# A change to a kernel

A Trainium2 kernel in raw Bass. Each change is traced through the code before it is run; then its result is given, and at the end why.

## The inputs

From the reference program:

~~~python
D_MODEL = 1024
BATCH = 1
SEQ = 2048
DEPTH = 2
CHUNK = 64
HEAD_DIM = 64
RMS_EPS = 1e-6
ATTN_SCALE = HEAD_DIM ** -0.5
A_HEADS = 4
A_V_DIM = 2 * HEAD_DIM
A_QK = A_HEADS * 2 * HEAD_DIM
A_WIDTH = A_HEADS * A_V_DIM
A_Q_BLOCK = 128
B_HEADS = 8
B_KV_HEADS = 2
B_GROUP = B_HEADS // B_KV_HEADS
B_WIDTH = B_HEADS * HEAD_DIM
B_KV = B_KV_HEADS * HEAD_DIM
WINDOW = 128
WINDOW_CHUNKS = WINDOW // CHUNK
T5_BUCKETS = 32
T5_MAX_DIST = 128
C_HEADS = 16
C_WIDTH = C_HEADS * HEAD_DIM
C_LEFT_CHUNKS = 8
C_BAND = (C_LEFT_CHUNKS + 1) * CHUNK
C_REL_CLIP = 128
EVEN_SIZES = (A_QK, A_QK, A_WIDTH, A_WIDTH, B_WIDTH, B_KV, B_KV, B_WIDTH)
EVEN_IN = 2 * A_QK + 2 * A_WIDTH + 2 * B_WIDTH + 2 * B_KV
EVEN_OUT = A_WIDTH + B_WIDTH
ODD_IN = 4 * C_WIDTH
N_EVEN = (DEPTH + 1) // 2
N_ODD = DEPTH // 2
kernel_name = 'chunk_causal_hybrid_diffattn_swa_chunkattn'
_drawn_inputs = setup_inputs
def setup_inputs(seed: int = 0) -> dict:
    key = jax.random.key(seed)
    ks = jax.random.split(key, 12)
    def nrm(k, shape, scale):
        return jax.random.normal(k, shape, jnp.float32) * scale
    return {
        'x': nrm(ks[0], (BATCH, SEQ, D_MODEL), 1.0),
        'norm_g': 1.0 + nrm(ks[1], (DEPTH, D_MODEL), 0.02),
        'final_g': 1.0 + nrm(ks[2], (D_MODEL,), 0.02),
        't5_table': nrm(ks[3], (T5_BUCKETS, A_HEADS + B_HEADS), 0.2),
        'w_in_even': nrm(ks[4], (N_EVEN, D_MODEL, EVEN_IN), D_MODEL ** -0.5),
        'w_out_even': nrm(ks[5], (N_EVEN, EVEN_OUT, D_MODEL), EVEN_OUT ** -0.5),
        'lam_params': nrm(ks[6], (N_EVEN, 4, HEAD_DIM), 0.1),
        'subln_g': 1.0 + nrm(ks[7], (N_EVEN, A_V_DIM), 0.02),
        'sinks': nrm(ks[8], (N_EVEN, B_HEADS), 0.5),
        'w_in_odd': nrm(ks[9], (N_ODD, D_MODEL, ODD_IN), D_MODEL ** -0.5),
        'w_out_odd': nrm(ks[10], (N_ODD, C_WIDTH, D_MODEL), C_WIDTH ** -0.5),
        'c_rel_bias': nrm(ks[11], (N_ODD, C_HEADS, 2 * C_REL_CLIP + 1), 0.2),
    }
def setup_inputs(seed=0):
    import zlib
    import numpy as np
    out = dict(_drawn_inputs(seed))
    spreads = {}
    factors = {'norm_g': 4.019, 'final_g': 7.758, 'subln_g': 8.0, 'sinks': 64.0, 'c_rel_bias': 7.612}
    for name, (base, spread) in spreads.items():
        noise = np.random.default_rng([zlib.crc32(name.encode()), seed]).standard_normal(out[name].shape)
        drawn = base * np.exp(spread * noise) if base else spread * noise
        out[name] = jnp.asarray(drawn.astype(out[name].dtype))
    for name, factor in factors.items():
        out[name] = (out[name] * factor).astype(out[name].dtype)
    return out
~~~

## The kernel

This version passes the check below. Parts that the changes do not touch are left out, as marked.

~~~python
from contextlib import ExitStack
import concourse.bass as bass
from concourse import mybir
F32 = mybir.dt.float32
F32R = mybir.dt.float32r
ALU = mybir.AluOpType
ACT = mybir.ActivationFunctionType
AX = mybir.AxisListType
P = 128
SEQ, D = 2048, 1024
KC = D // P
TILES = SEQ // P
BLK = 512
NBLK = SEQ // BLK
TPB = BLK // P
HD = 64
EPS = 1e-6
SCALE = HD ** -0.5
A_HEADS, B_HEADS, B_GROUP, C_HEADS = 4, 8, 4, 16
# ... lines 20 to 25 left out
REL = 383
# ... lines 27 to 51 left out
class Stage:
    def __init__(self, nc, ctx, name, before=None):
        self.nc, self.ctx, self.name, self.before = nc, ctx, name, before
# ... lines 55 to 58 left out
    def sb(self, name, shape, dt=F32):
        return self.ctx.enter_context(self.nc.sbuf_tensor(f"{self.name}_{name}", shape, dt))
    def ps(self, name, shape):
        return self.ctx.enter_context(self.nc.psum_tensor(f"{self.name}_{name}", shape, F32))
    def sem(self, name):
        self.semaphores.append(self.ctx.enter_context(self.nc.semaphore(f"{self.name}_{name}")))
# ... lines 65 to 67 left out
def project(nc, before, name, keep, x_dram, g_dram, w_dram, w_loaded, blocks, slabs, scr, held, ahead, src=None, ready=None):
    with ExitStack() as ctx:
        st = Stage(nc, ctx, name, before)
        norm = g_dram is not None
        HK, HT = KC // 2, BLK
# ... lines 73 to 129 left out
        QUADS = ((0, 0), (1, 1), (1, 0), (0, 1))
        def tile_of(b):
            q, side = divmod(b, 2)
            p, q = divmod(q, PAIRS)
# ... lines 134 to 197 left out
        def block_of(n):
            e, quad = divmod(n, 4)
            p, s = divmod(e, N)
            rows, cols = QUADS[quad]
            return blocks[2 * slabs[s] + cols], p * 2 * HT + rows * HT
# ... lines 203 to 220 left out
        block = ctx.enter_context(nc.Block())
# ... lines 222 to 327 left out
        def _(sp):
# ... lines 329 to 369 left out
            def spread_row(r):
                sp.wait_ge(rows_stored, 48)
                one = scr[("row_a", "row_b", "row_c")[r]][0:1, 0:1]
                heads = (A_HEADS, B_HEADS, C_HEADS)[r]
                rows = bass.AP(tensor=one.tensor, offset=one.offset, ap=[[REL, heads], [0, P], [1, REL]])
                sp.dma_start(scr[("skew_a", "skew_b", "skew_c")[r]][:, :, 0:REL], rows).then_inc(rows_spread, 16)
# ... lines 376 to 404 left out
            for e in range(G):
                p, s = divmod(e, N)
# ... lines 407 to 430 left out
        def _(act):
# ... lines 432 to 444 left out
            def high(q, o):
# ... lines 446 to 448 left out
                nc.scalar.activation(a_hi[o][:, :, tokens_of(q)], bank_of(q, o)[:, :, :], ACT.Copy).then_inc(cast, 1)
# ... lines 450 to 455 left out
            def cast_weights(e, k):
# ... lines 457 to 463 left out
                nc.scalar.activation(w_hi[:, k, :, :], w_source(e, k), ACT.Copy).then_inc(w_cast, 1)
            def leave(n):
# ... lines 466 to 473 left out
                if kind == "v":
                    act.wait_ge(v_turned, v_index[n] + 1)
                    nc.scalar.activation(hi_out[:, buf, :].bitcast(F32), turned[v_index[n] % 2][:, :, :].rearrange("p t c -> p (t c)"), ACT.Copy).then_inc(act_done, 1)
                    return
                act.wait_ge(taken, taken_at(n))
                if kind == "qk":
                    nc.scalar.activation(hi_out[:, buf, :], full_out[:, buf, :], ACT.Copy, scale=factor).then_inc(act_done, 1)
# ... lines 481 to 498 left out
            nc.scalar.activation(first_sum[:, :], acc[0][:, :], ACT.Copy).then_inc(copied, 1)
# ... lines 500 to 516 left out
            for e in range(1, G):
                p, s = divmod(e, N)
# ... lines 519 to 523 left out
                nc.scalar.activation(first_sum[:, :], acc[4 * e % 6][:, :], ACT.Copy).then_inc(copied, 1)
# ... lines 525 to 587 left out
        def _(dve):
# ... lines 589 to 685 left out
            def fill_row(row, tab, heads, part):
                runs = t5_runs()
                cut = (len(runs) + 1) // 2
                for start, length, b in (runs[:cut], runs[cut:])[part]:
                    last = nc.vector.tensor_copy(row[:, start:start + length], tab[:, b:b + 1].to_broadcast([heads, length]))
# ... lines 691 to 769 left out
            for e in range(1, G):
                p, s = divmod(e, N)
# ... lines 772 to 854 left out
        def _(pe):
# ... lines 856 to 909 left out
            def product(e, k):
                p, s = divmod(e, N)
# ... lines 912 to 976 left out
class FirstAhead:
    LOADED = 16 * 6
    SPARED = 16 * 12
    def __init__(self, nc, ctx, scr, low):
        self.scr, self.low = scr, low
        self.loaded = ctx.enter_context(nc.semaphore("first_ahead"))
    def load(self, eng, part, row, rows, slots):
        cols = slice(0, BLK)
        source = self.scr[part][row:row + 2 * HD, cols].rearrange("(m p) t -> p m t", p=HD)
        eng.dma_start(self.low[rows, slots, cols].bitcast(F32), source).then_inc(self.loaded, 16)
    def keys(self, eng):
        for part, rows in (("qh", slice(0, HD)), ("ql", slice(HD, P))):
            self.load(eng, part, A_W, rows, slice(0, 2))
# ... lines 990 to 995 left out
class BandAhead:
    COLS = 3 * NEAR
    LOADED = 16 * 4
    def __init__(self, nc, ctx, scr, whole):
        self.scr, self.whole = scr, whole
        self.loaded = ctx.enter_context(nc.semaphore("band_ahead"))
# ... lines 1002 to 1007 left out
def skewed(rows, first, heads):
    one = rows[first:first + 1, 0:1, P - 1:P]
    return bass.AP(tensor=one.tensor, offset=one.offset, ap=[[ROW - 1, P], [P * ROW, heads], [1, NEAR]])
def diff_attn(nc, before, keep, scr, ssq, share, after, ahead):
    with ExitStack() as ctx:
        st = Stage(nc, ctx, "a", before)
# ... lines 1014 to 1019 left out
        PART = 2 * BLK
# ... lines 1021 to 1027 left out
        out_t = st.sb("out_t", [P, 2, BLK])
# ... lines 1029 to 1037 left out
        turned = st.ps("turned", [P, 2, BLK])
        o_ps = [st.ps(f"o{i}", [P, P]) for i in range(2)]
# ... lines 1040 to 1044 left out
        stored = st.sems("stored", 2)
# ... lines 1046 to 1068 left out
        block = ctx.enter_context(nc.Block())
        def load_map(eng, h, m, n):
            cols = slice(n * BLK, (n + 1) * BLK)
# ... lines 1072 to 1079 left out
        def _(sp):
            def load(h):
                b = h % 2
                for n in range(NBLK):
                    cols = slice(n * BLK, (n + 1) * BLK)
# ... lines 1085 to 1092 left out
            for n in range(G // TPB):
                h, r = divmod(n, NBLK)
                sp.wait_ge(out_left, n + 1)
                sp.dma_start(scr["ot"][h * P:(h + 1) * P, r * BLK:(r + 1) * BLK], out_t[:, n % 2, :]).then_inc(stored[n % 2], 16)
# ... lines 1097 to 1102 left out
            for b in range(2):
                sp.wait_ge(stored[b], 16 * (G // TPB // 2))
# ... lines 1105 to 1119 left out
        def _(pe):
# ... lines 1121 to 1139 left out
            def by_halves(source, t, cols):
                for r in range(2):
                    rows = slice(r * HD, (r + 1) * HD)
                    last = nc.tensor.transpose(turned[:, r, t * HD:(t + 1) * HD], source[rows, cols], keep["ident"][rows, rows])
# ... lines 1144 to 1166 left out
            def pv(g, k):
# ... lines 1168 to 1176 left out
                for t in range(at, at + tiles):
                    last = nc.tensor.matmul(o_ps[g % 2][:, :], prob_t[:, g % 2, t * P:(t + 1) * P], v_sb[h % 2][:, t, :], start=t == 0, stop=t == i)
# ... lines 1179 to 1195 left out
        def _(dve):
# ... lines 1197 to 1228 left out
            def output(g):
# ... lines 1230 to 1233 left out
                nc.vector.tensor_scalar(out[:, g % SLOTS, :], o_ps[g % 2][:, :], inv_sum[:, g % 8, 0:1], None, ALU.mult).then_inc(out_done, 1)
# ... lines 1235 to 1248 left out
        def _(act):
# ... lines 1250 to 1255 left out
            def leave(g, k):
# ... lines 1257 to 1262 left out
                nc.scalar.activation(prob_t[:, g % 2, at * P:(at + tiles) * P].rearrange("p (t r q) -> p t r q", r=2, q=HD), turned[:, :, 0:tiles * HD].rearrange("p r (t q) -> p t r q", q=HD), ACT.Copy).then_inc(prob_t_done, 1)
            def out_leaves(n):
                act.wait_ge(out_turned, n + 1)
                if n >= 2:
                    act.wait_ge(stored[n % 2], 16 * (n // 2))
                nc.scalar.activation(out_t[:, n % 2, :].rearrange("p (t r q) -> p t r q", r=2, q=HD),
                                     turned[:, :, 0:TPB * HD].rearrange("p r (t q) -> p t r q", q=HD), ACT.Copy, scale=keep["sub_g"][:, 0:1]).then_inc(out_left, 1)
# ... lines 1270 to 1276 left out
            act.dma_start(v_sb[0][:, 0:TPB, :], scr["v0_a"][0:BLK, 0:P].rearrange("(t p) c -> p t c", p=P)).then_inc(head_loaded[0][0], 16)
# ... lines 1278 to 1294 left out
class SmallReady:
    def __init__(self, nc, ctx, keep, scr, share):
        self.nc, self.keep, self.scr, self.share = nc, keep, scr, share
        self.v_flat = ctx.enter_context(nc.sbuf_tensor("ready_v", [P, SEQ], F32))
        self.v_sb = self.v_flat[:, :].rearrange("p (h t d) -> p h t d", h=2, d=HD)
        self.bias = ctx.enter_context(nc.sbuf_tensor("ready_bias", [P, B_HEADS, NEAR], F32))
        self.loaded, self.keys_loaded, self.bias_loaded, self.masked = (
            ctx.enter_context(nc.semaphore(f"ready_{x}")) for x in ("loaded", "keys_loaded", "bias_loaded", "masked"))
# ... lines 1303 to 1317 left out
    def fill_bias(self, pool):
        nc, bias, masked = self.nc, self.bias, self.masked
        pool.dma_start(bias[:, :, 0:NEAR], skewed(self.scr["skew_b"], 0, B_HEADS)).then_inc(self.bias_loaded, 16)
        pool.wait_ge(self.bias_loaded, 16)
        nc.gpsimd.memset(bias[0:HD, :, NEAR - HD:NEAR], MASKED).then_inc(masked, 1)
        pool.wait_ge(masked, 1)
        nc.gpsimd.memset(bias[0:HD, :, 0:HD], MASKED).then_inc(masked, 1)
        pool.wait_ge(masked, 2)
        nc.gpsimd.memset(bias[HD:P, :, 0:P], MASKED).then_inc(masked, 1)
        pool.wait_ge(masked, 3)
class SecondReady:
    def __init__(self, nc, ctx, w_dram, w_loaded):
        self.x = ctx.enter_context(nc.sbuf_tensor("ready_x", [P, 2, D], F32, side="right"))
        self.w = ctx.enter_context(nc.sbuf_tensor("ready_w", [P, KC * SLAB], F32, side="right"))
        self.x_loaded = [ctx.enter_context(nc.semaphore(f"ready_x{i}")) for i in range(4)]
        self.w_v, self.w_loaded = w_dram.rearrange("(c p) n -> p c n", p=P), w_loaded
    def load_tiles(self, sp, tiles):
        for b, t in enumerate((TPB, 0)):
            sp.dma_start(self.x[:, b, :], tiles[t]).then_inc(self.x_loaded[b], 16)
    def load_weights(self, pool):
        pool.dma_start(self.w[:, :].rearrange("p (c n) -> p c n", c=KC), self.w_v[:, :, 0:SLAB]).then_inc(self.w_loaded, 16)
class OutputReady:
    def __init__(self, nc, ctx, name, scr, heads, blocks):
        def sb(what, shape):
            return ctx.enter_context(nc.sbuf_tensor(f"{name}_{what}", shape, F32, side="right"))
        self.nc, self.heads, self.earlier = nc, heads, KC - heads // 2
        self.o, self.g = ([blocks[2 * b + x].bitcast(F32).rearrange("p a (c t) -> p (a c) t", t=BLK) for b in range(2)] for x in (0, 1))
        self.wide = sb("wide", [P, 2, KC, P])
        self.sums, self.inv_sums = sb("sums", [P, heads, TILES]), sb("inv_sums", [P, heads, TILES])
        self.inverted, self.widened = (ctx.enter_context(nc.semaphore(f"{name}_{x}")) for x in ("inverted", "widened"))
        self.tile_loaded = [ctx.enter_context(nc.semaphore(f"{name}_tile_loaded{i}")) for i in range(TPB)]
        self.stored = [ctx.enter_context(nc.semaphore(f"{name}_stored{i}")) for i in range(2)]
        self.ot, self.gt = (scr[x].rearrange("(c p) t -> p c t", p=P) for x in ("ot", "gt"))
    def load(self, sp):
        for i in range(TPB):
            for buf, part in ((self.o[0], self.ot), (self.g[0], self.gt)):
                sp.dma_start(buf[:, :, i * P:(i + 1) * P], part[:, :, i * P:(i + 1) * P]).then_inc(self.tile_loaded[i], 16)
    def widen(self, t, rms):
        nc, n = self.nc, self.earlier
        if n:
            nc.gpsimd.tensor_copy(self.wide[:, t % 2, 0:n, :], rms[:, :, t:t + 1].to_broadcast([P, n, P])).then_inc(self.widened, 1)
        nc.gpsimd.tensor_copy(self.wide[:, t % 2, n:KC, :].rearrange("p c (h d) -> p (c h) d", d=HD),
                              self.inv_sums[:, :, t:t + 1].to_broadcast([P, self.heads, HD])).then_inc(self.widened, 1)
def band_attn(nc, before, name, keep, scr, heads, back, q_row, k_row, v_dram, skew, o_row, w_dram, w_loaded, w_hi, w_lo, post, share, ahead):
    with ExitStack() as ctx:
        st = Stage(nc, ctx, name, before)
        q_sb = [[share[4 * b + x] for x in range(2)] for b in range(2)]
        k_sb = [[share[4 * b + 2 + x] for x in range(2)] for b in range(2)]
        v_sb = st.sb("v", [P, 2, 2, TILES, HD])
        sums = post.sums
        WIDE = (back + 1) * P
        MAIN = 4
        bias = st.sb("bias", [P, 4, WIDE])
        prob = st.sb("prob", [P, 4, WIDE])
        prob_t = st.sb("prob_t", [P, 2, back + 1, 2, P])
        o_out = st.sb("o_out", [P, 2, BLK])
        neg_max = st.sb("neg_max", [P, 4])
        logits = [st.ps(f"logits{i}", [P, 2 * BLK]) for i in range(2)]
        END = BLK + NEAR
        turned = st.ps("turned", [P, 2, BLK])
        turned_far = st.ps("turned_far", [P, BLK])
        o_ps = st.ps("o", [P, BLK])
        HALVES = 2
# ... lines 1381 to 1387 left out
        qk_done, max_done, exp_done, pv_done, o_done = (
            st.sem(x) for x in ("qk_done", "max_done", "exp_done", "pv_done", "o_done"))
        pair_turned, far_begun, main_copied, far_copied = (st.sem(x) for x in ("pair_turned", "far_begun", "main_copied", "far_copied"))
        stored = post.stored
# ... lines 1392 to 1395 left out
        HP = heads // 2
        PAIRS = HP * TILES
        GROUP = 4
        STORES = TILES // GROUP
# ... lines 1400 to 1406 left out
        fars = [sum(width(e) > MAIN for e in range(s)) for s in range(PAIRS + 1)]
        block = ctx.enter_context(nc.Block())
        def values(hp, tiles):
            return v_dram[2 * hp:2 * hp + 2].rearrange("h p t d -> p h t d")[:, :, tiles, :]
        def first_piece(eng, n, x):
            cols = slice(*FIRST[n])
            part = scr[("qh", "ql")[x]]
            if FIRST[n][1] > ahead.COLS:
                eng.dma_start(q_sb[0][x][:, cols].bitcast(F32), part[q_row:q_row + P, cols]).then_inc(first_loaded[n], 16)
                eng.dma_start(k_sb[0][x][:, cols].bitcast(F32), part[k_row:k_row + P, cols]).then_inc(first_loaded[n], 16)
            if x == 0:
                tiles = slice(FIRST[n][0] // P, FIRST[n][1] // P)
                eng.dma_start(v_sb[:, 0, :, tiles, :], values(0, tiles)).then_inc(first_loaded[n], 16)
        def load_qk(eng, hp, n):
            b, cols, loaded = hp % 2, slice(n * HALF, (n + 1) * HALF), pair_loaded[hp % 2][n]
            for x, part in enumerate((scr["qh"], scr["ql"])):
                eng.dma_start(q_sb[b][x][:, cols].bitcast(F32), part[q_row + hp * P:q_row + (hp + 1) * P, cols]).then_inc(loaded, 16)
                eng.dma_start(k_sb[b][x][:, cols].bitcast(F32), part[k_row + hp * P:k_row + (hp + 1) * P, cols]).then_inc(loaded, 16)
        def load_v(eng, hp, n):
            tiles = slice(n * HALF // P, (n + 1) * HALF // P)
            eng.dma_start(v_sb[:, hp % 2, :, tiles, :], values(hp, tiles)).then_inc(v_loaded[hp % 2][n], 16)
        @block.sync
        def _(sp):
            for n in range(len(FIRST)):
                first_piece(sp, n, 0)
            for n in range(HALVES):
                load_qk(sp, 1, n)
                load_v(sp, 1, n)
            def store(hp, r):
                n = STORES * hp + r
                sp.wait_ge(o_done, n + 1)
                rows = slice(o_row + hp * P, o_row + (hp + 1) * P)
                sp.dma_start(scr["ot"][rows, r * BLK:(r + 1) * BLK], o_out[:, n % 2, :]).then_inc(stored[n % 2], 16)
            for hp in range(HP):
                for r in range(STORES):
                    store(hp, r)
                    if r == 0 and 1 <= hp < HP - 1:
                        sp.wait_ge(qk_done, TILES * hp)
                        for n in range(HALVES):
                            load_qk(sp, hp + 1, n)
                        sp.wait_ge(pv_done, TILES * hp)
                        for n in range(HALVES):
                            load_v(sp, hp + 1, n)
                    if r == 0 and hp == HP - 1:
                        sp.wait_ge(stored[0], 16 * (STORES // 2 * hp + 1))
                        sp.wait_ge(stored[1], 16 * (STORES // 2 * hp))
                        sp.wait_ge(qk_done, TILES * hp)
                        post.load(sp)
        @block.gpsimd
        def _(pool):
            masks = [0]
            def mask(ins):
                masks[0] += 1
                ins.then_inc(bias_masked, 1)
                pool.wait_ge(bias_masked, masks[0])
            def load_bias(hp):
                if hp >= 2:
                    pool.wait_ge(max_done, 2 * TILES * (hp - 1))
                two = slice(2 * (hp % 2), 2 * (hp % 2) + 2)
                pool.dma_start(bias[:, two, WIDE - NEAR:WIDE], skewed(skew, 2 * hp, 2)).then_inc(bias_loaded[hp % 2], 16)
            def finish_bias(hp):
                pool.wait_ge(bias_loaded[hp % 2], 16 * (hp // 2 + 1))
                two = slice(2 * (hp % 2), 2 * (hp % 2) + 2)
                nc.gpsimd.memset(bias[0:HD, two, WIDE - HD:WIDE], MASKED).then_inc(bias_set, 1)
                pool.wait_ge(bias_set, hp + 1)
            load_bias(0)
            mask(nc.gpsimd.memset(bias[:, 0:2, 0:WIDE - NEAR], 0.0))
            mask(nc.gpsimd.memset(bias[HD:P, 0:2, 0:HD], MASKED))
            finish_bias(0)
            load_bias(1)
            mask(nc.gpsimd.memset(bias[:, 2:4, 0:WIDE - NEAR], 0.0))
            mask(nc.gpsimd.memset(bias[HD:P, 2:4, 0:HD], MASKED))
            finish_bias(1)
            st.clear_before(pool)
            pool.wait_ge(first_loaded[-1], 16 * (LOADS + 1))
            def weights(n):
                cols = slice(n * W_PART, (n + 1) * W_PART)
# ... lines 1484 to 1490 left out
            for n in range(D // W_PART):
                if 2 <= n < HP:
# ... lines 1493 to 1496 left out
            pool.wait_ge(post.inverted, 1)
            post.widen(0, None)
            post.widen(1, None)
        @block.tensor
        def _(pe):
            def qk(s):
                hp, i = divmod(s, TILES)
# ... lines 1504 to 1513 left out
                cuts = [(END - w * P, BLK, i - w + 1)] if w > 2 else []
                near = min(w, 2)
                cuts.append((END - near * P, END, i - near + 1))
                for lo, hi, tile in cuts:
                    for n, (x, y) in enumerate(((0, 0), (0, 1), (1, 0))):
                        for half in range(2):
                            rows = slice(half * HD, (half + 1) * HD)
                            last = nc.tensor.matmul(logits[half][:, lo:hi], q_sb[b][x][rows, i * P:(i + 1) * P],
                                                    k_sb[b][y][rows, tile * P:tile * P + hi - lo], start=n == 0, stop=n == 2)
                last.then_inc(qk_done, 1)
            def transposes(s):
# ... lines 1525 to 1532 left out
                for n in range(len(upper)):
# ... lines 1534 to 1537 left out
                    for part, (a, t) in enumerate((upper[n], lower[n])):
                        rows = slice(part * HD, (part + 1) * HD)
                        to = turned[:, part, (2 * t + a) * HD:(2 * t + a + 1) * HD] if t < MAIN else turned_far[:, (2 * part + a) * HD:(2 * part + a + 1) * HD]
                        last = nc.tensor.transpose(to, prob[rows, (2 * s + a) % 4, t * P:(t + 1) * P], keep["ident"][rows, rows])
# ... lines 1542 to 1544 left out
            def pv(s):
                hp, i = divmod(s, TILES)
# ... lines 1547 to 1549 left out
                if s % GROUP == 0 and s >= GROUP:
                    pe.wait_ge(o_done, s // GROUP)
# ... lines 1552 to 1559 left out
                for t in range(w):
                    for half in range(2):
                        v = v_sb[:, hp % 2, half, i - w + 1 + t, :]
                        last = nc.tensor.matmul(o_ps[half * HD:(half + 1) * HD, at:at + P], v,
# ... lines 1564 to 1573 left out
        def _(dve):
            def maximum(s, half):
                hp, i = divmod(s, TILES)
# ... lines 1577 to 1581 left out
                dve.wait_ge(qk_done, s + 1)
                b = 2 * (hp % 2) + half
                nc.vector.tensor_tensor_reduce(out=prob[:, j, 0:n], in0=logits[half][:, END - n:END], in1=bias[:, b, WIDE - n:WIDE],
                                               scale=1.0, scalar=HIGHEST, op0=ALU.add, op1=ALU.min, accum_out=neg_max[:, j:j + 1]).then_inc(max_done, 1)
            def main_leaves(s):
                dve.wait_ge(pair_turned, s + 1)
                if s >= 2:
                    dve.wait_ge(pv_done, s - 1)
                n = full(s)
                nc.vector.tensor_copy(prob_t[:, s % 2, 0:n, :, :].rearrange("p t a (r q) -> p r (t a) q", r=2),
                                      turned[:, :, 0:n * P].rearrange("p r (x q) -> p r x q", q=HD)).then_inc(main_copied, 1)
            for s in range(PAIRS + 1):
                if s < PAIRS:
                    maximum(s, 0)
                    maximum(s, 1)
                if s >= 1:
                    main_leaves(s - 1)
            dve.wait_ge(exp_done, 2 * PAIRS)
            nc.vector.reciprocal(post.inv_sums[:, :, :], sums[:, :, :]).then_inc(post.inverted, 1)
        @block.scalar
        def _(act):
            def exponential(s, half):
                hp, i = divmod(s, TILES)
                j = (2 * s + half) % 4
                act.wait_ge(max_done, 2 * s + half + 1)
                p = prob[:, j, 0:width(s) * P]
                nc.scalar.activation(p, p, ACT.Exp, bias=neg_max[:, j:j + 1], scale=-1.0,
                                     accum_out=sums[:, 2 * hp + half, i:i + 1]).then_inc(exp_done, 1)
            def output_leaves(n):
                act.wait_ge(pv_done, (n + 1) * GROUP)
                if n >= 2:
                    act.wait_ge(stored[n % 2], 16 * (n // 2))
                nc.scalar.activation(o_out[:, n % 2, :], o_ps[:, :], ACT.Copy).then_inc(o_done, 1)
            def far_leaves(s):
                act.wait_ge(pair_turned, s + 1)
                if s >= 2:
                    act.wait_ge(pv_done, s - 1)
                nc.scalar.copy(prob_t[:, s % 2, MAIN, :, :].rearrange("p a (r q) -> p r a q", r=2),
                               turned_far[:, 0:2 * P].rearrange("p (r a q) -> p r a q", r=2, a=2)).then_inc(far_copied, 1)
            for n in range(len(FIRST)):
                first_piece(act, n, 1)
            for s in range(PAIRS + 2):
                if 1 <= s <= PAIRS and width(s - 1) > MAIN:
                    far_leaves(s - 1)
                if s < PAIRS:
                    exponential(s, 0)
                    exponential(s, 1)
                if s >= 2 and (s - 2) % GROUP == GROUP - 1:
                    output_leaves((s - 2) // GROUP)
        return st
def small_attn(nc, before, keep, scr, w_dram, w_loaded, w_hi, w_lo, post, share, ready, ssq, rms):
    with ExitStack() as ctx:
        st = Stage(nc, ctx, "b", before)
        q_sb = [[share[4 * b + x] for x in range(2)] for b in range(2)]
        k_sb = [[share[4 * b + 2 + x] for x in range(2)] for b in range(2)]
        v_sb, bias, sums = ready.v_sb, ready.bias, post.sums
# ... lines 1638 to 1644 stand in the diff
        W_PART = P
        w_raw = st.sb("w_raw", [P, KC, W_PART])
        logits = [[st.ps(f"logits{b}{half}", [P, BLK]) for half in range(2)] for b in range(2)]
        turned = st.ps("turned", [P, 2, BLK])
        o_ps = st.ps("o", [P, 2, BLK])
        HALVES = 2
        HALF = SEQ // HALVES
        pair_loaded = [st.sems(f"pair_loaded{b}_", HALVES) for b in range(2)]
        qk_done, max_done, exp_done, turned_done, copied, pv_done, o_done = (
            st.sem(x) for x in ("qk_done", "max_done", "exp_done", "turned_done", "copied", "pv_done", "o_done"))
        sink_less, sink_done, summed = (st.sem(x) for x in ("sink_less", "sink_done", "summed"))
        mean_done, root_done, rms_done = (st.sem(x) for x in ("mean_done", "root_done", "rms_done"))
        w_hi_done, w_lo_done = (st.sem(x) for x in ("w_hi_done", "w_lo_done"))
        stored = post.stored
        w_v = w_dram.rearrange("(c p) n -> p c n", p=P)
        HP = B_HEADS // 2
        PER = TILES // TWO
        N = HP * PER
        STORES = TILES // TPB
        LOADS = 2
        def k_set(hp):
            return 2 * hp // B_GROUP
        def width(i):
            return min(i, 1) + 1
        def tiles_of(n):
            return [(j, n % PER * TWO + j) for j in range(TWO)]
        def copies_of(n):
            return [(0, 2), (4, 8)] if n % PER == 0 else [(0, 8)]
        copies = [sum(len(copies_of(m)) for m in range(n)) for n in range(N + 1)]
        block = ctx.enter_context(nc.Block())
        def load_q(eng, hp, n):
            b, cols = hp % 2, slice(n * HALF, (n + 1) * HALF)
            for x, part in enumerate((scr["qh"], scr["ql"])):
                row = 2 * A_W + hp * P
                eng.dma_start(q_sb[b][x][:, cols].bitcast(F32), part[row:row + P, cols]).then_inc(pair_loaded[b][n], 16)
        @block.sync
        def _(sp):
            ready.load_more(sp)
            for hp in range(HP):
                for r in range(STORES):
# ... lines 1685 to 1691 stand in the diff
                            load_q(sp, hp + 1, half)
                    if r == 0 and hp == HP - 1:
                        sp.wait_ge(stored[0], 16 * (STORES // 2 * hp + 1))
                        sp.wait_ge(stored[1], 16 * (STORES // 2 * hp))
                        sp.wait_ge(qk_done, PER * hp)
                        post.load(sp)
        @block.gpsimd
        def _(pool):
            st.clear_before(pool)
            def weights(n):
                cols = slice(n * W_PART, (n + 1) * W_PART)
                if n >= 1:
                    pool.wait_ge(w_lo_done, n)
                pool.dma_start(w_raw[:, :, :], w_v[:, :, cols]).then_inc(w_loaded, 16)
                pool.wait_ge(w_loaded, 16 + 16 * n)
                nc.gpsimd.tensor_copy(w_hi[:, :, cols], w_raw[:, :, :]).then_inc(w_hi_done, 1)
                pool.wait_ge(w_hi_done, 1 + n)
                nc.gpsimd.tensor_tensor(w_lo[:, :, cols], w_raw[:, :, :], w_hi[:, :, cols].bitcast(F32), ALU.subtract).then_inc(w_lo_done, 1)
            for n in range(D // W_PART):
                weights(n)
            pool.wait_ge(w_lo_done, D // W_PART)
            pool.wait_ge(post.inverted, 1)
            post.widen(0, rms)
            post.widen(1, rms)
        @block.tensor
        def _(pe):
            def qk(n):
                hp = n // PER
                b, kb = hp % 2, k_set(hp)
                if n == 0:
                    pe.wait_ge(ready.loaded, ready.LOADED)
                if hp >= 2 and n % PER % (PER // HALVES) == 0:
                    pe.wait_ge(pair_loaded[b][n % PER // (PER // HALVES)], 16 * LOADS * (hp // 2))
                if n == 2 * PER:
                    pe.wait_ge(ready.keys_loaded, ready.KEYS_LOADED)
                if n >= 2:
                    pe.wait_ge(max_done, 2 * TWO * (n - 1))
                for j, i in tiles_of(n):
                    w = width(i)
                    to = slice(j * NEAR + (2 - w) * P, (j + 1) * NEAR)
                    for step, (x, y) in enumerate(((0, 0), (0, 1), (1, 0))):
                        for half in range(2):
                            rows = slice(half * HD, (half + 1) * HD)
                            last = nc.tensor.matmul(logits[n % 2][half][:, to], q_sb[b][x][rows, i * P:(i + 1) * P],
                                                    k_sb[kb][y][rows, (i - w + 1) * P:(i + 1) * P], start=step == 0, stop=step == 2)
                last.then_inc(qk_done, 1)
            def transposes(n):
                if n >= 1:
                    pe.wait_ge(copied, copies[n])
                for j, i in tiles_of(n):
                    for a in range(2):
                        pe.wait_ge(exp_done, 2 * TWO * n + 2 * j + a + 1)
                        for t in range(width(i)):
                            at = (4 * j + 2 * t + a) * HD
                            for part in range(2):
                                rows = slice(part * HD, (part + 1) * HD)
                                last = nc.tensor.transpose(turned[:, part, at:at + HD], prob[rows, n % 2, j, a, t * P:(t + 1) * P], keep["ident"][rows, rows])
                last.then_inc(turned_done, 1)
            def pv(n):
                hp = n // PER
                pe.wait_ge(copied, copies[n + 1])
                if n % 2 == 0 and n >= 4:
                    pe.wait_ge(o_done, n // 2 - 1)
                for j, i in tiles_of(n):
                    w = width(i)
                    at = (n % 2 * TWO + j) * P
                    for t in range(w):
                        for half in range(2):
                            last = nc.tensor.matmul(o_ps[half * HD:(half + 1) * HD, n // 2 % 2, at:at + P], v_sb[:, k_set(hp), i - w + 1 + t, :],
# ... lines 1761 to 1770 left out
        def _(dve):
# ... lines 1772 to 1791 left out
                    dve.wait_ge(pv_done, n - 1)
                for lo, hi in copies_of(n):
                    nc.vector.tensor_copy(prob_t[:, n % 2, lo:hi, :].rearrange("p x (r q) -> p r x q", r=2),
                                          turned[:, :, lo * HD:hi * HD].rearrange("p r (x q) -> p r x q", q=HD)).then_inc(copied, 1)
            for n in range(N + 1):
                if n < N:
                    maxima(n)
                if n == N:
                    dve.wait_ge(max_done, 2 * TWO * N)
                    nc.vector.tensor_tensor(sink_exp[:, :, :], neg_max[:, :, :], keep["sink"][:, :].unsqueeze(2).to_broadcast([P, B_HEADS, TILES]), ALU.subtract).then_inc(sink_less, 1)
                if n >= 1:
                    leaves(n - 1)
            dve.wait_ge(root_done, 1)
            link(nc.vector.reciprocal(rms[:, :, :], root[:, :, :]))
            sharpen(nc, link, rms[:, :, :], mean[:, :, :], root[:, :, :])
            dve.wait_ge(exp_done, 2 * TWO * N)
            dve.wait_ge(sink_done, 1)
            nc.vector.tensor_tensor(sums[:, :, :], sums[:, :, :], sink_exp[:, :, :], ALU.add).then_inc(summed, 1)
            dve.wait_ge(summed, 1)
            nc.vector.reciprocal(post.inv_sums[:, :, :], sums[:, :, :]).then_inc(post.inverted, 1)
        @block.scalar
        def _(act):
            def exponentials(n):
                hp = n // PER
                for j, i in tiles_of(n):
                    for half in range(2):
                        h = 2 * hp + half
                        act.wait_ge(max_done, 2 * TWO * n + 2 * j + half + 1)
                        p = prob[:, n % 2, j, half, 0:width(i) * P]
# ... lines 1821 to 1829 stand in the diff
                if n == N:
                    act.wait_ge(sink_less, 1)
                    nc.scalar.activation(sink_exp[:, :, :], sink_exp[:, :, :], ACT.Exp).then_inc(sink_done, 1)
                    act.wait_ge(mean_done, 1)
                    nc.scalar.activation(root[:, :, :], mean[:, :, :], ACT.Sqrt).then_inc(root_done, 1)
                if n >= 2 and n % 2 == 1:
                    output_leaves(n // 2 - 1)
        return st
def output(nc, before, name, keep, scr, x_dram, w_hi, w_lo, y_dram, norm_dram, gain_dram, post, rms=None, after=None):
    with ExitStack() as ctx:
        st = Stage(nc, ctx, name, before)
        o_sb, g_sb = post.o, post.g
        m_hi = st.sb("m_hi", [P, 2, KC, P], F32R)
        m_lo = st.sb("m_lo", [P, 2, KC, P], F32R)
        gated, mix = st.sb("gated", [P, KC, P]), st.sb("mix", [P, KC, P])
        x_sb = st.sb("x", [P, 2, D])
        y_sb = st.sb("y", [P, 2, D])
        n_sb = st.sb("n", [P, 2, D])
        gain = st.sb("gain", [P, D])
        ssq, mean, root, inv = (st.sb(x, [P, TILES]) for x in ("ssq", "mean", "root", "inv"))
        acc = [st.ps(f"acc{i}", [P, BLK]) for i in range(4)]
        junk = st.ps("junk", [P, D])
        spread = st.ps("spread", [P, 2, KC * HD])
        spread_tokens = spread[:, :, :].rearrange("p r (c t) -> p c r t", t=HD)
        spread_done, scaled = (st.sem(x) for x in ("spread_done", "scaled"))
        gain_loaded = st.sem("gain_loaded")
        blk_loaded, x_loaded, y_stored, n_stored = (st.sems(x, 2) for x in ("blk_loaded", "x_loaded", "y_stored", "n_stored"))
        mixed, hi_done, lo_done, mm_done, y_done = (st.sem(x) for x in ("mixed", "hi_done", "lo_done", "mm_done", "y_done"))
        sq_done, mean_done, root_done, inv_done, normed = (st.sem(x) for x in ("sq_done", "mean_done", "root_done", "inv_done", "normed"))
        ot = scr["ot"].rearrange("(c p) t -> p c t", p=P)
        gt = scr["gt"].rearrange("(c p) t -> p c t", p=P)
        x_v, y_v, n_v = (None if d is None else d.rearrange("(t p) d -> t p d", p=P) for d in (x_dram, y_dram, norm_dram))
        block = ctx.enter_context(nc.Block())
        @block.gpsimd
        def _(pool):
            st.clear_before(pool)
            if after is not None:
                after.load_weights(pool)
            for t in range(2, TILES):
                pool.wait_ge(spread_done, t - 1)
                post.widen(t, rms)
        @block.sync
        def _(sp):
            def load_block(b):
                if b >= 2:
                    sp.wait_ge(mixed, TPB * (b - 1))
                    sp.wait_ge(lo_done, TPB * (b - 1))
                    sp.wait_ge(post.stored[1], 16 * post.heads)
                for buf, part in ((o_sb, ot), (g_sb, gt)):
                    sp.dma_start(buf[b % 2][:, :, :], part[:, :, b * BLK:(b + 1) * BLK]).then_inc(blk_loaded[b % 2], 16)
            def load_x(t):
                if t >= 2:
                    sp.wait_ge(y_done, 2 * (t - 1))
                sp.dma_start(x_sb[:, t % 2, :], x_v[t]).then_inc(x_loaded[t % 2], 16)
            load_x(0)
            load_x(1)
            sp.dma_start(gain[:, :], gain_dram.partition_broadcast(P)).then_inc(gain_loaded, 16)
            for t in range(TILES):
                if t + 2 < TILES:
                    load_x(t + 2)
                if t == 0:
                    load_block(1)
                elif t % TPB == 0 and t // TPB + 1 < NBLK:
                    load_block(t // TPB + 1)
                if y_v is not None:
                    sp.wait_ge(y_done, 2 * (t + 1))
                    sp.dma_start(y_v[t], y_sb[:, t % 2, :]).then_inc(y_stored[t % 2], 16)
                sp.wait_ge(normed, t + 1)
                sp.dma_start(n_v[t], n_sb[:, t % 2, :]).then_inc(n_stored[t % 2], 16)
                if after is not None and t == TPB + 2:
                    sp.wait_ge(n_stored[0], 16 * (TPB // 2 + 1))
                    after.load_tiles(sp, n_v)
            for s in n_stored + (y_stored if y_v is not None else []):
                sp.wait_ge(s, 16 * TILES // 2)
        @block.scalar
        def _(act):
            def hi(t):
                act.wait_ge(mixed, t + 1)
                if t >= 2:
                    act.wait_ge(mm_done, 2 * (t - 1))
                nc.scalar.activation(m_hi[:, t % 2, :, :], mix[:, :, :], ACT.Copy).then_inc(hi_done, 1)
# ... lines 1911 to 1921 left out
        def _(dve):
# ... lines 1923 to 1927 left out
            def split(t):
                b = t // TPB
                if b == 0:
                    dve.wait_ge(post.tile_loaded[t], 32)
# ... lines 1932 to 1943 left out
            for t in range(TILES):
# ... lines 1945 to 1951 left out
                for half in range(2):
                    u = 2 * t + half
                    dve.wait_ge(mm_done, u + 1)
                    cols = slice(half * BLK, (half + 1) * BLK)
# ... lines 1956 to 1964 left out
        def _(pe):
            def spreads(t):
                if t >= 1:
                    pe.wait_ge(scaled, t)
                pe.wait_ge(post.widened, (t + 1) * (2 if post.earlier else 1))
                for c in range(KC):
                    for r in range(2):
                        rows = slice(r * HD, (r + 1) * HD)
                        last = nc.tensor.transpose(spread[:, r, c * HD:(c + 1) * HD], post.wide[rows, t % 2, c, :], keep["ident"][rows, rows])
                last.then_inc(spread_done, 1)
            spreads(0)
            for t in range(TILES):
# ... lines 1977 to 1979 left out
                for half in range(2):
# ... lines 1981 to 1984 left out
                    for c in range(KC):
                        for mt, wt in ((m_hi, w_hi), (m_lo, w_hi), (m_hi, w_lo)):
                            last = nc.tensor.matmul(acc[u % 4][:, :], mt[:, t % 2, c, :], wt[:, c, half * BLK:(half + 1) * BLK],
# ... lines 1988 to 1997 left out
def trunk(nc, src, out):
    scr = {name: nc.dram_tensor(f"scr_{name}", shape, dt, kind="Internal").ap() for name, shape, dt in (
        ("qh", (2 * C_W, SEQ), F32), ("ql", (2 * C_W, SEQ), F32), ("gt", (D, SEQ), F32), ("ot", (D, SEQ), F32),
# ... lines 2001 to 2003 left out
    with ExitStack() as ctx:
        keep = {name: ctx.enter_context(nc.sbuf_tensor(f"keep_{name}", shape, F32)) for name, shape in (
            ("ident", [P, P]), ("sink", [P, B_HEADS]), ("sub_g", [P, 1]), ("nlam", [P, 1]))}
        w_loaded = [ctx.enter_context(nc.semaphore(f"w_loaded{i}")) for i in range(6)]
        x, norm_g = src["x"][0], src["norm_g"]
        def out_weights(where, name):
            return [where.enter_context(nc.sbuf_tensor(f"{name}_{part}", [P, KC, D], F32R, side="right")) for part in ("hi", "lo")]
# ... lines 2011 to 2016 left out
        ssq, rms = (ctx.enter_context(nc.sbuf_tensor(name, [P, A_HEADS, TILES], F32)) for name in ("ssq_a", "rms_a"))
        with ExitStack() as later:
            with ExitStack() as both:
                low = both.enter_context(nc.sbuf_tensor("share0_low", [P, 6, SEQ], F32R))
# ... lines 2021 to 2024 left out
                with ExitStack() as near:
# ... lines 2026 to 2030 left out
                    high = mid.enter_context(nc.sbuf_tensor("share0_high", [P, 2, SEQ], F32R, side="right"))
                    share += [high[:, x, :] for x in range(2)]
                    post = OutputReady(nc, mid, "post0", scr, B_HEADS, [low[:, 2 * x:2 * x + 2, :] for x in range(3)] + [high[:, :, :]])
                    stage = small_attn(nc, stage, keep, scr, src["w_out_even"][0], w_loaded[1], w_hi, w_lo, post, share, small, ssq, rms)
                with mid:
                    stage = output(nc, stage, "o0", keep, scr, x, w_hi, w_lo, scr["x1"], scr["xn"], norm_g[1], post, rms, second)
            whole = ctx.enter_context(nc.sbuf_tensor("share1", [P, 8, SEQ], F32R))
# ... lines 2038 to 2040 left out
        with ExitStack() as mid:
            w_hi, w_lo = out_weights(mid, "w_out1")
            post = OutputReady(nc, mid, "post1", scr, C_HEADS, [whole[:, 2 * x:2 * x + 2, :] for x in range(4)])
            stage = band_attn(nc, stage, "c", keep, scr, C_HEADS, 4, 0, C_W, scr["v1"], scr["skew_c"], 0,
                              src["w_out_odd"][0], w_loaded[3], w_hi, w_lo, post, [whole[:, x, :] for x in range(8)], band_ahead)
            stage = output(nc, stage, "o1", keep, scr, scr["x1"], w_hi, w_lo, None, out, src["final_g"], post)
# ... lines 2047 to 2059 left out
~~~

## The check

Each version is built for the chip and then run in the instruction-level simulator with its race detector on. The run must end, and the outputs must be finite and agree with the reference within bounds. A version can fail by a data race, a semaphore race, a deadlock, NaN or inf, wrong values, a read of memory that it has not written, or a refusal by the build. The simulator fills memory that was never written with NaN and refuses most reads of bytes that still belong to an earlier tile.

## Change 1, to the kernel above

~~~diff
--- before.py
+++ after.py
@@ -1638,7 +1638,8 @@
         TWO = 2
         prob = st.sb("prob", [P, 2, TWO, 2, NEAR])
         prob_t = st.sb("prob_t", [P, 2, 4 * TWO, P])
-        o_out = st.sb("o_out", [P, 2, BLK])
+        OUTS = 4
+        o_out = st.sb("o_out", [P, OUTS, BLK])
         neg_max = st.sb("neg_max", [P, B_HEADS, TILES])
         sink_exp = st.sb("sink_exp", [P, B_HEADS, TILES])
         mean, root = st.sb("mean", [P, A_HEADS, TILES]), st.sb("root", [P, A_HEADS, TILES])
@@ -1685,7 +1686,7 @@
                     n = STORES * hp + r
                     sp.wait_ge(o_done, n + 1)
                     rows = slice(A_W + hp * P, A_W + (hp + 1) * P)
-                    sp.dma_start(scr["ot"][rows, r * BLK:(r + 1) * BLK], o_out[:, n % 2, :]).then_inc(stored[n % 2], 16)
+                    sp.dma_start(scr["ot"][rows, r * BLK:(r + 1) * BLK], o_out[:, n % OUTS, :]).then_inc(stored[n % 2], 16)
                     if r == 0 and 1 <= hp < HP - 1:
                         sp.wait_ge(qk_done, PER * hp)
                         for half in range(HALVES):
@@ -1821,9 +1822,9 @@
                         nc.scalar.activation(p, p, ACT.Exp, bias=neg_max[:, h, i:i + 1], scale=-1.0, accum_out=sums[:, h, i:i + 1]).then_inc(exp_done, 1)
             def output_leaves(g):
                 act.wait_ge(pv_done, 2 * (g + 1))
-                if g >= 2:
-                    act.wait_ge(stored[g % 2], 16 * (g // 2))
-                nc.scalar.activation(o_out[:, g % 2, :], o_ps[:, g % 2, :], ACT.Copy).then_inc(o_done, 1)
+                if g >= OUTS:
+                    act.wait_ge(stored[g % 2], 16 * ((g - OUTS) // 2 + 1))
+                nc.scalar.activation(o_out[:, g % OUTS, :], o_ps[:, g % 2, :], ACT.Copy).then_inc(o_done, 1)
             for n in range(N + 2):
                 if n < N:
                     exponentials(n)
~~~

### Trace

1. The hunks in order.
   - Hunk 1: `o_out` in `small_attn` grows from `[P, 2, BLK]` to `[P, OUTS, BLK]` with `OUTS = 4`, so SBUF use rises from 4096 to 8192 bytes per partition.
   - Hunk 2: the store on sync reads slot `n % OUTS`; it still increments `stored[n % 2]`.
   - Hunk 3: `output_leaves(g)` writes slot `g % OUTS`; its wait starts at `g >= 4`, on `stored[g % 2]` at `16 * ((g - OUTS) // 2 + 1)`. The PSUM bank `g % 2` is unchanged.

2. Slots. HP = 4, STORES = TILES // TPB = 4, so n and g run 0..15. PER = 16 // 2 = 8 and N = 32. The store of n waits `o_done >= n + 1`, and `output_leaves(g)` makes the (g+1)-th increment in order on one engine. Writer and reader agree: g = 0 uses slot 0, g = 5 slot 1, g = 15 slot 3. Each store therefore reads the slot its own evacuation wrote.

3. Reuse. Question: does the wait cover the store of g - 4? For g = 4 it is `stored[0] >= 16`; stores on stored[0] are n = 0, 2, 4, and so on, and n = 0 is the first. For g = 5, stored[1] >= 16, n = 1. For g = 6, stored[0] >= 32, n = 0 and 2. For g = 15, stored[1] >= 16*(11//2+1) = 96, the sixth odd store, n = 11. The nominal counts are right.

4. Is the count met only by the intended DMAs? In the old code, evacuation g waited for store g - 2, so at most one store per semaphore was outstanding. Now store n = 0 and store n = 2 may both be in flight on stored[0]: evacuation 2 no longer waits for store 0, and sync waits only `o_done >= 3` before issuing store 2. The Trainium skill's DMA page says that each of up to 16 engines posts its own increment, that completion is not FIFO per issuer, and that two DMAs in flight sharing one semaphore let a threshold pass before the earlier has landed.

5. Does the wait at g = 4 see both? Sync issues store 0 after `o_done >= 1`, store 1 after 2, store 2 after 3, store 3 after 4. Evacuation 4 waits stored[0] >= 16. Store 2 was issued after o_done 3, with no wait on stored[0]. Both may add to stored[0], so 16 can be composed of increments of store 0 and store 2. Slot 0 could then be rewritten while store 0 still reads it. For g = 6, 32 requires stores 0 and 2, but store 4 is issuable after o_done 5, before evacuation 6, and may contribute as well.

6. Is another wait on sync ordering store 0 before store 2? For hp = 0, the `r == 0 and 1 <= hp < HP - 1` load branch is off, and the last-pair branch needs hp = 3. `ready.load_more(sp)` precedes the stores; its body is left out, but it comes before any of them. Between stores 0 and 2 sync waits only on o_done. On act, evacuations 2 and 3 wait only pv_done, which rests on PE work; PE's `o_done >= n // 2 - 1` concerns PSUM evacuation, not stores. So nothing printed orders them.

7. The last-pair branch: at n = 12 sync waits `stored[0] >= 16 * (2*3 + 1) = 112`, seven even stores, n = 0..12, all those issued so far. `stored[1] >= 96` is six odd stores, n = 1..11, also all issued by then. Both are full totals of what has been issued, so neither is ambiguous.

8. PSUM and deadlock. `o_ps` bank g % 2 is written by `pv` after `o_done >= n // 2 - 1`: n = 4 waits 1, which is evacuation 0. The change leaves this untouched. Evacuation 4 needs store 0, which needs only o_done 1, so no cycle appears.

9. Space grows by 2 KiB per partition in this stage. The total cannot be formed from the printed lines, so it stays a small doubt. Operands keep their shapes: `o_out[:, g % OUTS, :]` is 512 fp32, as before.

10. Downstream: `post.stored` totals are consumed by `load_block` through `16 * post.heads = 128`, eight odd stores, n = 1..15, which still matches.

11. Weighing. The fault is that two DMAs with no order between them increment one semaphore, while `act.wait_ge(stored[g % 2], ...)` is at an intermediate count either can help meet. This holds from g = 4 on. The thresholds are right as totals, yet the wait does not identify the store it needs. The detector is expected to report a semaphore race at that wait; the slot overwrite against a store still reading is the same fault seen as data.

Verdict before the run: it fails with a semaphore race (chance of passing: 8 in 100).

### Result

The version failed with a semaphore race.

~~~text
SemaphoreRace: Activation (I-13913) waits for semaphore $188 post0_stored0 >= 16, which can be met by SP (I-11994) (incremented it to 16) and also by SP (I-11998) (incremented it to 32): on hardware the wait may pass after either.
~~~

## Trying a fix

Steps 4 and 5 found it: $188 `post0_stored0 >= 16` is `output_leaves(4)` on Activation; SP I-11994 is store 0, SP I-11998 store 2. Sync, which issues both, must wait for store n - 2 before store n; the four slots stay.

~~~diff
--- before.py
+++ after.py
@@ -1687,4 +1687,6 @@
                     sp.wait_ge(o_done, n + 1)
                     rows = slice(A_W + hp * P, A_W + (hp + 1) * P)
+                    if n >= 2:
+                        sp.wait_ge(stored[n % 2], 16 * (n // 2))
                     sp.dma_start(scr["ot"][rows, r * BLK:(r + 1) * BLK], o_out[:, n % OUTS, :]).then_inc(stored[n % 2], 16)
                     if r == 0 and 1 <= hp < HP - 1:
~~~

Store 2 now follows `stored[0] >= 16`, so its increments come after those that `output_leaves(4)` counts; every later pair behaves alike. Store 15 also waits for store 13, which evacuation 15 no longer does and which `load_block(1)` reads. Sync waits only for stores it has issued, so no cycle forms, and no space or semaphore is added. A left-out line that relied on the old evacuation waits is the remaining risk. Chance of passing: 92 in 100.

The patched version passed the check.

The run confirms the patched count; the patched version was not run on a chip. The patch cures the fault: all four slots stay, while same-parity stores give up their overlap. "must wait" is too strong: this is one sufficient repair. The forecast's reading of store 13 was not tested alone: the message names only the wait on `post0_stored0`.

## Why change 1 failed

The deciding rule is that an increment which a wait did not count is safe when ordered after that wait or after the increments it counted; that of store 2 is ordered after neither. It rests on the Trainium skill's DMA page, where in-flight stores can fill one count together. Before the change, `if g >= 2:` with `16 * (g // 2)` gave that order. A chip is exposed too: slot 0 may be overwritten while still read, though how often was not measured.

The trace in hindsight. The verdict was right. Steps 4 to 6 decided it.

Step 9 is false: "Space grows by 2 KiB per partition". The slots go from 2 × 512 × 4 = 4096 to 8192 bytes, so growth is 4 KiB.

Step 11 is false at the end: "This holds from g = 4 on". It holds at g = 4, but not at g = 15. For g = 15 the threshold is 96 on `stored[1]`, and store 13 follows sync's own wait for `stored[1] >= 96`, so only stores 1 to 11 can meet it.

Step 10 checks only the total of 128. It passes over `load_block(1)`, which has no wait on `stored` and reads what store 13 writes. Evacuation 15 waited for 112, store 13 included, before the change, and for 96 after it. In the patched version sync waits for 112 before store 15.

The run reached the simulator, which settles the space doubt of step 9.

To carry over. When a change adds output slots and delays the reuse wait, count how many DMAs can then be in flight on each completion semaphore. If two can, and the increments of the one that a wait does not count are ordered neither after that wait nor after the increments it counts, the threshold no longer identifies the older one.
